# A change to a kernel

A Trainium2 kernel in raw Bass. Each change is traced through the code before it is run; then its result is given, and at the end why.

## The inputs

From the reference program:

~~~python
D_MODEL = 1024
BATCH = 1
SEQ = 256
DEPTH = 1
DEC_BATCH = 1
DEC_SEQ = 1024
PAST_LEN = 512
GRID_W = 64
HEAD_DIM = 128
N_HEADS = D_MODEL // HEAD_DIM
N_KV_HEADS = N_HEADS // 4
Q_BLOCK = 128
ROPE_THETA = 10000.0
ATTN_W = N_HEADS * HEAD_DIM
KV_W = N_KV_HEADS * HEAD_DIM
POOL_WINDOWS = (2, 4, 8, 16)
POOL_GROUPS = len(POOL_WINDOWS)
POOL_W = D_MODEL // 2
POOL_GC = POOL_W // POOL_GROUPS
IN_W = ATTN_W + 2 * KV_W + POOL_W + 2 * D_MODEL
N_EXP_GROUPS = 4
EXP_PER_GROUP = 4
N_EXPERTS = N_EXP_GROUPS * EXP_PER_GROUP
TOP_K = 2
D_EXPERT = 256
EPS = 1e-6
kernel_name = "hybrid_diffusion_prefix_gqa_pool_hiermoe_step"
_drawn_inputs = setup_inputs
def setup_inputs(seed: int = 0) -> dict:
    key = jax.random.key(seed)
    ks = jax.random.split(key, 26)
    f32 = jnp.float32
    nrm = lambda k, shape, s: jax.random.normal(k, shape, f32) * s
    return {
        'x_prompt': nrm(ks[0], (BATCH, SEQ, D_MODEL), 1.0),
        'x_sample': nrm(ks[1], (DEC_BATCH, DEC_SEQ, D_MODEL), 1.0),
        'cache_k': nrm(ks[2], (DEC_BATCH, DEPTH, PAST_LEN, N_KV_HEADS, HEAD_DIM), 1.0),
        'cache_v': nrm(ks[3], (DEC_BATCH, DEPTH, PAST_LEN, N_KV_HEADS, HEAD_DIM), 1.0),
        'c': nrm(ks[4], (DEC_BATCH, D_MODEL), 1.0),
        'c_ctx': nrm(ks[5], (D_MODEL,), 1.0),
        'norm1_g': 1.0 + nrm(ks[6], (DEPTH, D_MODEL), 0.02),
        'norm2_g': 1.0 + nrm(ks[7], (DEPTH, D_MODEL), 0.02),
        'w_ada': nrm(ks[8], (DEPTH, D_MODEL, 6 * D_MODEL), 0.5 * D_MODEL ** -0.5),
        'b_ada': nrm(ks[9], (DEPTH, 6 * D_MODEL), 0.02),
        'w_in': nrm(ks[10], (DEPTH, D_MODEL, IN_W), D_MODEL ** -0.5),
        'q_norm_g': 1.0 + nrm(ks[11], (DEPTH, HEAD_DIM), 0.02),
        'k_norm_g': 1.0 + nrm(ks[12], (DEPTH, HEAD_DIM), 0.02),
        'w_pool': nrm(ks[13], (DEPTH, POOL_GROUPS, POOL_GC, POOL_GC), POOL_GC ** -0.5),
        'pool_scale': 1.0 + nrm(ks[14], (DEPTH, POOL_W), 0.02),
        'w_branch_a': nrm(ks[15], (DEPTH, ATTN_W, D_MODEL), ATTN_W ** -0.5),
        'w_branch_b': nrm(ks[16], (DEPTH, POOL_W, D_MODEL), POOL_W ** -0.5),
        'w_out': nrm(ks[17], (DEPTH, D_MODEL, D_MODEL), D_MODEL ** -0.5),
        'w_router_group': nrm(ks[18], (DEPTH, D_MODEL, N_EXP_GROUPS), D_MODEL ** -0.5),
        'w_router_expert': nrm(ks[19], (DEPTH, D_MODEL, N_EXPERTS), D_MODEL ** -0.5),
        'w_exp_gate': nrm(ks[20], (DEPTH, N_EXPERTS, D_MODEL, D_EXPERT), D_MODEL ** -0.5),
        'w_exp_up': nrm(ks[21], (DEPTH, N_EXPERTS, D_MODEL, D_EXPERT), D_MODEL ** -0.5),
        'w_exp_down': nrm(ks[22], (DEPTH, N_EXPERTS, D_EXPERT, D_MODEL), D_EXPERT ** -0.5),
        'final_norm_g': 1.0 + nrm(ks[23], (D_MODEL,), 0.02),
    }
def setup_inputs(seed=0):
    import zlib
    import numpy as np
    out = dict(_drawn_inputs(seed))
    spreads = {}
    factors = {'cache_k': 8.0,
     'cache_v': 8.0,
     'norm1_g': 2.887,
     'norm2_g': 5.567,
     'q_norm_g': 8.0,
     'k_norm_g': 3.092,
     'pool_scale': 8.0,
     'final_norm_g': 2.902}
    for name, (base, spread) in spreads.items():
        noise = np.random.default_rng([zlib.crc32(name.encode()), seed]).standard_normal(out[name].shape)
        drawn = base * np.exp(spread * noise) if base else spread * noise
        out[name] = __import__('jax').numpy.asarray(drawn.astype(out[name].dtype))
    for name, factor in factors.items():
        out[name] = (out[name] * factor).astype(out[name].dtype)
    return out
~~~

## The kernel

This version passes the check below. Parts that the changes do not touch are left out, as marked.

~~~python
from collections import namedtuple
from contextlib import ExitStack
import numpy as np
import concourse.bass as bass
from concourse import mybir
ALU = mybir.AluOpType
ACT = mybir.ActivationFunctionType
AX = mybir.AxisListType
F32 = mybir.dt.float32
F32R = mybir.dt.float32r
I32 = mybir.dt.int32
P = 128
D = 1024
CTX, LAT, PAST = 256, 1024, 512
TOK = CTX + LAT
TILES = TOK // P
CTX_TILES = CTX // P
KC = D // P
# ... lines 19 to 27 left out
PAIR = 2 * P
QUAD = 32
N_ADA = 6 * D // PAIR
# ... lines 31 to 43 left out
class Tally:
    def __init__(self, eng, sem):
        self.eng, self.sem, self.n, self.extra = eng, sem, 0, 0
    def step(self, ins):
        ins.then_inc(self.sem, 1)
        self.n += 1
        self.eng.wait_ge(self.sem, self.extra + self.n)
    def enter(self, i, per):
        self.start, self.per, self.extra = self.n, per, i * per
# ... lines 53 to 55 left out
def build(nc, io, last_block=99):
    with ExitStack() as ctx:
        base = (nc.sbuf_base + 31) // 32 * 32
        def at(name, shape, dt, off):
            return nc.alloc_sbuf_tensor_at(name, shape, dt, offset=base + off)
# ... lines 61 to 65 left out
        KB = 1024
        RA, RHL, RKV, RW, RS, RC = 0, 40 * KB, 120 * KB, 176 * KB, 200 * KB, 205 * KB
# ... lines 68 to 76 left out
        cs = small("cs", [P, KC, 2])
        vecs = small("vecs", [P, 70])
        mods = small("mods", [P, 48, 2])
# ... lines 80 to 93 left out
        short_max_, short_nmax, short_sum, short_inv = (small(n, [P, GRP]) for n in ("short_max", "short_nmax", "short_sum", "short_inv"))
        h_hi = at("h_hi", [P, KC, TOK], F32R, RHL)
        h_lo = at("h_lo", [P, KC, TOK], F32R, RHL + 40 * KB)
# ... lines 97 to 102 stand in the diff
        w_hi = [at(f"w_hi{j}", [P, KC, P], F32R, RW + (8 + 8 * j) * KB) for j in range(2)]
        w_lo = [at(f"w_lo{j}", [P, KC, P], F32R, RW + (12 + 8 * j) * KB) for j in range(2)]
# ... lines 105 to 110 stand in the diff
        win = [at(f"win{j}", [P, XPW], F32, RA + 5376 * (2 + j)) for j in range(2)]
        icnt = at("icnt", [P, TOK], F32, RA + 5376 * 4)
        wpool = at("wpool", [P, 4, P], F32, RA + 27 * KB)
        gst = [at(f"gst{j}", [P, TOK], F32, RA + (30 + 5 * j) * KB) for j in range(2)]
        dpool = at("dpool", [P, 4, TOK], F32, RKV)
        qT = at("qT", [P, HEADS, TOK], F32, RA)
        cos = at("cos", [P, LAT], F32, RKV + 28 * KB)
        sin = at("sin", [P, LAT], F32, RKV + 32 * KB)
        rtmp = at("rtmp", [P, LAT], F32, RKV + 36 * KB)
        sq = [at(f"sq{j}", [P, TOK], F32, RKV + (40 + 5 * j) * KB) for j in range(2)]
        rsb = at("rsb", [P, TOK], F32, RKV + 50 * KB)
        kT_hi = at("kT_hi", [P, KV, KEYS], F32R, RKV)
        kT_lo = at("kT_lo", [P, KV, KEYS], F32R, RKV + 14 * KB)
        vals = at("vals", [P, KEY_TILES, KV * HD], F32, RKV + 28 * KB)
        kraw = [stage, at("kraw1", [P, TOK], F32, RKV + 40 * KB)]
        vraw = [stage, at("vraw1", [P, TOK], F32, RKV + 45 * KB)]
        kc_raw = at("kc_raw", [P, KV, PAST], F32, RKV + 50 * KB)
        gate_raw = at("gate_raw", [P, TOK], F32, RKV + 50 * KB)
        gst_late = [at(f"gst_late{j}", [P, TOK], F32, RW + (11 + 5 * j) * KB) for j in range(2)]
        sq_hi = at("sq_hi", [P, GRP, P], F32R, RW)
        sq_lo = at("sq_lo", [P, GRP, P], F32R, RW + 2 * KB)
# ... lines 132 to 138 stand in the diff
                  "s_q s_scored s_neg_max s_exped s_normed s_turned s_out_a s_out_d s_pv s_pv_out late_raw").split():
            s[n] = sem("b1_" + n)
        x_in = [sem(f"x_in{t}") for t in range(TILES)]
        ada_first = [sem(f"ada_first{b}") for b in range(8)]
        XP_PAIRS, GATE_PAIRS, Q_PAIRS = 2, 7, 4
        G0, Q0, K0, V0, L0 = 2, 9, 13, 14, 15
        N_PAIRS = 16
        def pass_wait(pool):
            pool.sem_inc(passed, 1)
# ... lines 148 to 161 left out
        with nc.Block() as block:
            @block.sync
            def _(sp):
                sp.dma_start(cc[:], io["cvec"]).then_inc(s["c_in"], 16)
                for t in range(TILES):
                    sp.dma_start(xt[:, t, :], io["x"][t]).then_inc(x_in[t], 16)
                    if t == 0:
                        sp.dma_start(ident[:], io["ident"]).then_inc(s["consts"], 16)
                    if t == 1:
                        sp.dma_start(vecs[:], io["vecs"]).then_inc(s["consts"], 16)
                for i, b in enumerate(FIRST):
                    if i >= 6:
                        sp.wait_ge(s["fa_mm"], i - 5)
# ... lines 175 to 180 stand in the diff
                def load_ada(n, j):
                    if isinstance(n, int) and n == 4:
# ... lines 183 to 192 stand in the diff
                    if c:
                        sp.wait_ge(s["xp_used"], c)
                    sp.dma_start(icnt[:], io["icnt"][c:c + 1, :].broadcast_to([P, TOK])).then_inc(s["icnt_in"], 16)
# ... lines 196 to 199 left out
                def store_gate(i, j):
                    sp.wait_ge(s[f"gate_r{j}"], i + 1)
                    sp.dma_start(io["gates"][bass.ds(2 * i + j, 1)].rearrange("o p n -> p (o n)"), gst[j][:]).then_inc(s[f"gate_st{j}"], 16)
                with sp.Fori(0, GATE_PAIRS - 1) as i:
                    load_w(i + G0 + 1)
# ... lines 205 to 211 left out
                for c in range(4):
                    sp.wait_ge(s["py_out"], 3 * (c + 1))
                    sp.dma_start(io["poolT"][c], sq[c % 2][:]).then_inc(s["py_st"], 16)
                    sp.wait_ge(s["py_st"], 16 * (c + 1))
                    if c == 0:
                        sp.wait_ge(s["d_done"], 4)
                        sp.dma_start(cos[:], io["cos"]).then_inc(s["rope"], 16)
                        sp.dma_start(sin[:], io["sin"]).then_inc(s["rope"], 16)
# ... lines 220 to 225 left out
                sp.wait_ge(s["rs_used"], 2 * Q_PAIRS + 2)
# ... lines 227 to 241 left out
            def _(pe):
                def turn_x(t):
                    pe.wait_ge(s["x_scaled"], t + 1)
                    if t == 0:
                        pe.wait_ge(s["consts"], 32)
                    if t >= X_BUFS:
                        pe.wait_ge(s["xT_outa"], t - X_BUFS + 1)
                        pe.wait_ge(s["xT_outd"], t - X_BUFS + 1)
# ... lines 250 to 252 left out
                    mm.then_inc(s["xT_ps"], 1)
                def vector_times(w):
                    for k in range(KC):
                        c = k % 4 * QUAD
                        mm = pe.matmul(psum[c:c + QUAD, ROWS_AT:ROWS_AT + PAIR], cs32[:, k, :], w[:, k, :], start=(k < 4), stop=(k >= 4))
                    return mm
                def turn_rows(rows):
                    for m in range(2):
                        mm = pe.matmul(psum[:, AUX[1] + 2 * m:AUX[1] + 2 * m + 2], rows[:, m * P:(m + 1) * P], sel[:, 0:2], start=True, stop=True)
                    return mm
                def first_ada(i):
                    pe.wait_ge(ada_first[i], 16)
                    pe.wait_ge(s["fa_rows"], i)
                    vector_times(ada_first_buf[i]).then_inc(s["fa_mm"], 1)
                def first_turn(i):
# ... lines 268 to 284 stand in the diff
                    pe.wait_ge(s[f"ps_free{j}"], n)
                    for k in range(KC):
                        mm = project_k(j, k)
                        if k in hooks:
                            hooks[k]()
                    mm.then_inc(s[f"mm{j}"], 1)
# ... lines 291 to 298 left out
                pe.wait_ge(s["c_silu"], 1)
                pe.wait_ge(s["xT_outa"], TILES)
                pe.wait_ge(s["xT_outd"], TILES)
# ... lines 302 to 305 left out
                def first_chunks(j, p):
                    for k in (2 * p, 2 * p + 1):
                        pe.wait_ge(s["h_hi_r"], k + 1)
                        pe.wait_ge(s["h_lo_r"], k + 1)
# ... lines 310 to 321 left out
                first_pair(3)
                first_chunks(0, 2)
                first_chunks(1, 2)
                first_chunks(0, 3).then_inc(s["mm0"], 1)
# ... lines 326 to 335 stand in the diff
                def pooled(c):
                    for q, (g, w) in enumerate(GROUPS):
                        n = 3 * c + q
                        if n >= 2:
                            pe.wait_ge(s["py_out"], n - 1)
                        pe.matmul(psum[:, AUX[n % 2]:AUX[n % 2] + w], wpool[:, c, :], dpool[:, c, g:g + w],
                                  start=True, stop=True).then_inc(s["py_ps"], 1)
                project(Q0, 0, hooks={2 * c: lambda c=c: pooled(c) for c in range(4)})
# ... lines 344 to 357 left out
                def hooks(n, j):
# ... lines 359 to 421 left out
            def _(act):
                def act_out(t):
                    act.wait_ge(s["xT_ps"], t + 1)
                    nc.scalar.copy(xnT[:, 0:4, t * P:(t + 1) * P],
                                   psum[:, (t % X_BUFS) * 1024:(t % X_BUFS) * 1024 + 512].rearrange("p (k n) -> p k n", n=P)).then_inc(s["xT_outa"], 1)
                act.wait_ge(s["c_in"], 16)
                act.wait_ge(s["eps_r"], 1)
                nc.scalar.activation(cs[:], cc[:], ACT.Sigmoid).then_inc(s["c_sig"], 1)
                for t in range(TILES):
                    act.wait_ge(x_in[t], 16)
                    if t:
                        act.wait_ge(s["x_ss"], t)
                    nc.scalar.activation(sq_junk[:], xt[:, t, :], ACT.Square, accum_out=ssq[:, t:t + 1]).then_inc(s["x_ss"], 1)
                    if t % 2:
                        act.wait_ge(s["x_ss"], t + 1)
                        h = slice(t - 1, t + 1)
                        nc.scalar.activation(rstd[:, h], ssq[:, h], ACT.Sqrt, bias=eps[:], scale=1.0 / D).then_inc(s["x_sq"], 1)
# ... lines 439 to 443 left out
                def split(n, j):
                    act.wait_ge(s["w_in0"], 16 * (n + 1))
# ... lines 446 to 449 left out
                for k in range(KC):
                    act.wait_ge(s["h_raw"], k + 1)
                    nc.scalar.copy(h_hi[:, k, :], xnT[:, k, :]).then_inc(s["h_hi_r"], 1)
                for n in range(XP_PAIRS):
                    for j in range(2):
                        split(n + 1, j)
                        act.wait_ge(s[f"mm{j}"], n + 1)
                        act.wait_ge(s["pad0"], 6)
                        if n:
                            act.wait_ge(s["d_done"], j + 1)
                        for (o, g, w) in XSEG:
                            ins = nc.scalar.copy(xpad[j][:, o:o + w], psum[:, par_sets[j] + g:par_sets[j] + g + w])
                            ins.then_inc(s["xp_in"], 1)
                        act.wait_ge(s["xp_in"], 2 * (2 * n + j + 1))
                        act.sem_inc(s[f"ps_free{j}"], 1)
                with act.Fori(0, GATE_PAIRS) as i:
                    for j in range(2):
                        act.wait_ge(s[f"mm{j}"], i + G0 + 1)
# ... lines 468 to 470 left out
                        act.sem_inc(s[f"ps_free{j}"], 1)
                        split(i + G0 + 1, j)
                for c in range(4):
                    for q, (g, w) in enumerate(GROUPS):
# ... lines 475 to 478 left out
                        nc.scalar.mul(sq[c % 2][:, g:g + w], psum[:, AUX[n % 2]:AUX[n % 2] + w],
                                      vecs[:, 66 + c:67 + c]).then_inc(s["py_out"], 1)
# ... lines 481 to 487 left out
                def root(n, j):
# ... lines 489 to 493 left out
                    act.wait_ge(s["rs_used"], 2 * n + j)
# ... lines 495 to 509 left out
                def v_rows(j):
# ... lines 511 to 516 left out
                    act.sem_inc(s[f"ps_free{j}"], 1)
# ... lines 518 to 520 left out
                def short_exp(z):
                    act.wait_ge(s["s_neg_max"], z + 1)
                    act.wait_ge(s["s_turned"], 2 * z)
                    for g in range(GRP):
                        nc.scalar.activation(sprob[:, g, :], psum[:, AUX[0] + CTX * g:AUX[0] + CTX * (g + 1)], ACT.Exp,
                                             bias=short_nmax[:, g:g + 1], scale=SCALE, accum_out=short_sum[:, g:g + 1]).then_inc(s["s_exped"], 1)
# ... lines 527 to 554 left out
                act.wait_ge(s["mm0"], L0 + 1)
# ... lines 556 to 567 left out
            def _(pool):
# ... lines 569 to 595 left out
                def short_split(z):
# ... lines 597 to 599 left out
                    else:
                        pool.wait_ge(s["w_lo1"], N_PAIRS)
# ... lines 602 to 611 left out
            def _(dve):
                own = Tally(dve, s["dve_c"])
                def inverse(r, a, t):
# ... lines 615 to 617 left out
                    own.step(nc.vector.tensor_scalar(t, t, -0.5, 1.5, ALU.mult, ALU.add))
# ... lines 619 to 621 left out
                dve.sem_inc(s["eps_r"], 1)
                own.step(nc.vector.memset(ones[:], 1.0))
                dve.wait_ge(s["c_sig"], 1)
# ... lines 625 to 630 stand in the diff
                def dve_out(t):
                    dve.wait_ge(s["xT_ps"], t + 1)
                    nc.vector.tensor_copy(xnT[:, 4:8, t * P:(t + 1) * P],
                                          psum[:, (t % X_BUFS) * 1024 + 512:(t % X_BUFS) * 1024 + 1024].rearrange("p (k n) -> p k n", n=P)).then_inc(s["xT_outd"], 1)
                def rows_out(j):
                    return nc.vector.tensor_copy(ada_rows[j][:], psum[:, ROWS_AT:ROWS_AT + PAIR])
                def turned_mods(c):
                    m = mods[:, c, :]
                    return nc.vector.tensor_tensor(m, psum[:, AUX[1]:AUX[1] + 4].rearrange("p (m q) -> p m q", m=2),
                                                   vecs[:, c].unsqueeze(2).broadcast_to([P, 2, 2]), ALU.add)
                def first_rows(i):
                    dve.wait_ge(s["fa_mm"], i + 1)
                    if i >= 2:
                        dve.wait_ge(s["fa_turn"], i - 1)
                    rows_out(i % 2).then_inc(s["fa_rows"], 1)
                def first_mods(i):
                    dve.wait_ge(s["fa_turn"], i + 1)
                    c = 2 * FIRST[i]
                    own.step(turned_mods(slice(c, c + 2)))
                    dve.sem_inc(s["fa_mods"], 1)
# ... lines 651 to 654 left out
                def modulate(k):
# ... lines 656 to 660 left out
                    ins.then_inc(s["h_raw"], 1)
                def low(k):
                    dve.wait_ge(s["h_hi_r"], k + 1)
                    nc.vector.tensor_tensor(h_lo[:, k, :], xnT[:, k, :], h_hi[:, k, :], ALU.subtract).then_inc(s["h_lo_r"], 1)
                for t in range(0, TILES, 2):
                    h = slice(t, t + 2)
                    dve.wait_ge(s["x_sq"], t // 2 + 1)
                    own.step(nc.vector.tensor_scalar(nsq[:, h], ssq[:, h], 1.0 / D, EPS, ALU.mult, ALU.add))
                    inverse(rstd[:, h], nsq[:, h], ntmp[:, h])
                    for u in (t, t + 1):
                        nc.vector.tensor_scalar(xt[:, u, :], xt[:, u, :], rstd[:, u:u + 1], None, ALU.mult).then_inc(s["x_scaled"], 1)
# ... lines 672 to 678 left out
                dve.wait_ge(s["xT_outa"], TILES)
                dve.wait_ge(s["xT_outd"], TILES)
# ... lines 681 to 686 left out
                        for i in (k + 2, k + 3):
                            first_rows(i)
                            first_mods(i)
# ... lines 690 to 710 stand in the diff
                    src = xpad[j]
                    lo, hi = 1, XPW
                    own.step(nc.vector.tensor_tensor(win[0][:, 1:XPW], src[:, 0:XPW - 1], src[:, 1:XPW], ALU.add))
                    src, sh = win[0], 1
                    for d in range(c):
                        dst = win[(d + 1) % 2]
                        lo, hi = lo + sh, hi - sh
                        own.step(nc.vector.tensor_tensor(dst[:, lo:hi], src[:, lo - sh:hi - sh], src[:, lo + sh:hi + sh], ALU.add))
                        src, sh = dst, 2 * sh
                    dve.wait_ge(s["icnt_in"], 16 * (c + 1))
# ... lines 721 to 725 left out
                    dve.sem_inc(s["xp_used"], 1)
                    for (o, g, w) in XSEG:
                        ins = nc.vector.tensor_tensor(dpool[:, c, g:g + w], dpool[:, c, g:g + w], xpad[j][:, o:o + w], ALU.subtract)
# ... lines 729 to 741 stand in the diff
                def norm_rope(n, j, dst_all, dst_parts):
                    dve.wait_ge(s["rt_sq"], 2 * n + j + 1)
                    own.step(nc.vector.tensor_scalar(nsq[:], psum[:, par_sets[j] + TOK:par_sets[j] + TOK + TILES], 1.0 / HD, EPS,
                                                     ALU.mult, ALU.add))
                    inverse(rt[:], nsq[:], ntmp[:])
                    dve.sem_inc(s["rt_r"], 1)
                    dve.wait_ge(s["rs_out"], 2 * (2 * n + j + 1))
                    is_k = isinstance(n, int)
                    own.step(nc.vector.scalar_tensor_tensor(out=dst_all, in0=psum[:, par_sets[j]:par_sets[j] + TOK],
                                                            scalar=vecs[:, 64 + int(is_k):65 + int(is_k)], in1=rsb[:], op0=ALU.mult, op1=ALU.mult))
                    dve.sem_inc(s[f"ps_free{j}"], 1)
                    dve.sem_inc(s["rs_used"], 1)
                    dve.sem_inc(s["q_raw"], 1)
# ... lines 755 to 757 left out
                    dve.sem_inc(s["q_sin"], 1)
                    dve.wait_ge(s["q_cos"], 2 * n + j + 1)
                    own.step(nc.vector.tensor_tensor(dst_parts(0, P), dst_parts(0, P), rtmp[:], ALU.add))
                dve.wait_ge(s["rope"], 32)
# ... lines 762 to 764 left out
                with dve.Fori(0, Q_PAIRS) as i:
                    own.enter(i, 24)
                    for j in range(2):
# ... lines 768 to 770 left out
                        dve.sem_inc(s["q_fin"], 1)
                    own.leave(Q_PAIRS)
                for j in range(2):
                    norm_rope(4, j, kraw[j][:], lambda a, b: kraw[j][a:b, CTX:TOK])
                    dve.sem_inc(s["k_fin"], 1)
# ... lines 776 to 780 left out
                def short_norm(z):
                    dve.wait_ge(s["s_exped"], GRP * (z + 1))
                    own.step(nc.vector.reciprocal(short_inv[:], short_sum[:]))
                    nc.vector.tensor_tensor(sprob[:], sprob[:], short_inv[:].unsqueeze(2).broadcast_to([P, GRP, CTX]), ALU.mult).then_inc(s["s_normed"], 1)
# ... lines 785 to 883 left out
        def over_units(eng, prologue, step, epilogue, own=None, per=0, merge_weights=lambda: None):
# ... lines 885 to 908 left out
        def routed(name, shape, dt=F32):
# ... lines 910 to 991 left out
        def over_experts(eng, step, own=None, per=0):
# ... lines 993 to 1022 left out
        with nc.Block() as block:
            @block.sync
            def _(sp):
                for q in range(2):
                    sp.dma_start(wb_raw[q][:], io["w_merge_b"][q]).then_inc(b_in[q], 16)
                for j in range(2):
                    sp.wait_ge(s[f"c_gate{j}"], 1)
                    sp.dma_start(io["gates"][2 * GATE_PAIRS + j], gst_late[j][:]).then_inc(s["c_st"], 16)
# ... lines 1031 to 1033 left out
                sp.dma_start(pool_raw[1][:], io["poolT"][1]).then_inc(loaded[1], 16)
                sp.wait_ge(s["a_zero"], 1)
                for t in range(TILES + 2):
                    sp.dma_start(io["y_sum"][t * P:(t + 1) * P, :], stage[:, 0:D]).then_inc(s["a_fill"], 16)
                sp.wait_ge(s["a_fill"], 16 * (TILES + 2))
                sp.dma_start(pool_raw[0][:], io["poolT"][0]).then_inc(loaded[0], 16)
                for b in range(3):
                    sp.wait_ge(s[f"a_turned{b}"], GRP * 15)
                for k in range(2, 4):
                    sp.dma_start(pool_raw[k][:], io["poolT"][k]).then_inc(loaded[k], 16)
                def load_gb(c):
                    sp.wait_ge(s["m_at_hi"], c + 1)
                    sp.wait_ge(s["m_at_lo"], c + 1)
                    sp.dma_start(merged[:, c, :], io["gates"][KC + c]).then_inc(landed[c], 16)
# ... lines 1048 to 1056 left out
                def load_ga(c):
                    if c:
                        sp.wait_ge(s["m_merged"], c)
                    sp.dma_start(stage[:], io["gates"][c]).then_inc(s["m_ga_in"], 16)
# ... lines 1061 to 1066 left out
                def store_h2(t):
                    sp.wait_ge(s["m_h2"], t + 1)
                    sp.dma_start(io["h2d"][t * P:(t + 1) * P, :], h2[t % 2][:]).then_inc(s[f"m_h2_st{t % 2}"], 16)
# ... lines 1070 to 1077 left out
                sp.dma_start(io["rows"][0:12 * KC, :], mrow[0][0:12 * KC, :]).then_inc(s["m_rows_st"], 16)
                sp.dma_start(io["rows"][12 * KC:14 * KC, :], mrow[1][0:2 * KC, :]).then_inc(s["m_rows_st"], 16)
# ... lines 1080 to 1124 left out
                def load_gu(e, q, c):
                    sp.wait_ge(s["e_gu"], 2 * e + c - 3)
                    sp.dma_start(gu_raw[q][:, c], w_gu[bass.ds(e, 1), :, c].rearrange("o p k n -> p (o k) n")).then_inc(s[f"e_gu_in{q}{c}"], 16)
                def load_dn(e, q):
                    sp.wait_ge(s["e_down"], 2 * e - 2)
                    sp.dma_start(dn_raw[q][:], w_dn[bass.ds(e, 1)].rearrange("o p k n -> p (o k) n")).then_inc(s[f"e_dn_in{q}"], 16)
                def step(e, q):
                    if more(e, 2):
                        load_gu(e + 2, q, 0)
                        load_gu(e + 2, q, 1)
                    if later(e, 1) and more(e, 1):
                        load_dn(e + 1, 1 - q)
# ... lines 1137 to 1143 left out
                sp.dma_start(final_g[:], io["final_g"].broadcast_to([P, D])).then_inc(s["f_final"], 16)
                sp.wait_ge(s["f_all"], 1)
                for t in range(TILES):
                    sp.dma_start(y[t][:], io["y_sum"][t * P:(t + 1) * P, :]).then_inc(landed[t], 16)
# ... lines 1148 to 1152 left out
            def _(pool):
# ... lines 1154 to 1166 left out
                def step(w, x, n, second=False):
                    if n is not None:
                        split(n, w)
                def merge_weights():
                    nc.gpsimd.memset(stage[:, 0:D], 0.0).then_inc(s["a_zero"], 1)
# ... lines 1172 to 1176 left out
                for j in range(2):
                    pool.wait_ge(s["r_x_row"], j + 1)
                    pass_wait(pool)
                    nc.gpsimd.indirect_dma_start(xg[j][0:T, :], None, io["h2d"], bass.IndirectOffsetOnAxis(x_row[j][0:T, :], 0)).then_inc(s[f"e_xg{j}"], 16)
# ... lines 1181 to 1188 left out
                def add_y(e, r):
# ... lines 1190 to 1192 left out
                    nc.gpsimd.indirect_dma_start(io["y_sum"], bass.IndirectOffsetOnAxis(y_row[r][0:T, :], 0), yst[r][0:T, :], None,
                                                 compute_op=ALU.add).then_inc(s[f"e_y_st{r}"], 16)
                def step(e, q):
                    if more(e, 2):
                        load_x(e + 2, 0)
                        load_x(e + 2, 1)
                    if later(e, 1):
                        add_y(e - 1, 0)
                        add_y(e - 1, 1)
# ... lines 1202 to 1292 left out
                def step(w, x, n, second=False):
                    for g in range(GRP):
                        block_(w, g)
                        if g < GRP - 1:
                            head(x, g + 1)
                    if n is not None:
                        head(n, 0)
                    tail(w)
# ... lines 1301 to 1456 left out
                def step(e, q):
                    if later(e, 2) and more(e, 1):
                        turn(e + 1, 0)
                    gate_up(e, q, 0)
                    if not later(e, 2):
                        turn(e + 1, 0)
                    if later(e, 1):
                        down(e - 1, 1 - q, 0)
                    if more(e, 1):
                        turn(e + 1, 1)
                    gate_up(e, q, 1)
                    if later(e, 1):
                        down(e - 1, 1 - q, 1)
# ... lines 1470 to 1516 left out
            def _(act):
# ... lines 1518 to 1536 left out
                def step(w, x, n, second=False):
                    for g in range(GRP):
                        high(w, 3 * g + 1)
                        high(w, 3 * g + 2)
                        if g < GRP - 1:
                            high(w, 3 * g + 3)
                            head(x, g + 1)
                        if second:
                            v_high(1, g)
                    row(w)
                    if n is not None:
                        head(n, 0)
                    high(x, 0)
# ... lines 1550 to 1660 left out
                def y_out(e, r):
# ... lines 1662 to 1665 left out
                    nc.scalar.mul(yst[r][0:T, :], psum[0:T, o:o + D], w_slot[0:T, bass.ds(2 * e + r, 1)]).then_inc(s["e_y"], 1)
                def step(e, q):
                    if later(e, 1) and more(e, 1):
                        x_high(e + 1, 1 - q, 0)
                    if more(e, 1):
                        gu_high(e + 1, 1 - q, 0)
                    from_low(e, 0)
                    if not later(e, 1):
                        x_high(1, 1, 0)
                        x_high(1, 1, 1)
                    sigmoid(e, 0)
                    hidden_high(e, q, 0)
                    if later(e, 1):
                        y_out(e - 1, 0)
                        if more(e, 1):
                            x_high(e + 1, 1 - q, 1)
                    if more(e, 1):
                        gu_high(e + 1, 1 - q, 1)
                    dn_high(e, q)
                    from_low(e, 1)
                    sigmoid(e, 1)
                    hidden_high(e, q, 1)
                    if later(e, 1):
                        y_out(e - 1, 1)
# ... lines 1690 to 1694 left out
                def body():
                    with act.Fori(0, SPARE) as i:
# ... lines 1697 to 1704 left out
                        nc.scalar.mul(yst[0][0:T, :], psum[0:T, Y_PS:Y_PS + D], w_slot[0:T, bass.ds(i + HOMES, 1)]).then_inc(s["o_y"], 1)
                    act.wait_ge(s["o_y"], SPARE)
                if_spare(act, body)
                act.sem_inc(s["f_clear"], 1)
                for t in range(TILES):
# ... lines 1710 to 1713 left out
                    nc.scalar.activation(junk[t % 2][:], total(t), ACT.Square, accum_out=ssq[:, t:t + 1]).then_inc(s["f_sq"], 1)
                    act.wait_ge(s["f_sq"], t + 1)
                    if t % 2:
                        nc.scalar.activation(rstd[:, t - 1:t + 1], ssq[:, t - 1:t + 1], ACT.Sqrt, bias=eps[:], scale=1.0 / D).then_inc(s["f_rt"], 1)
            @block.vector
            def _(dve):
# ... lines 1720 to 1750 left out
                def step(w, x, n, second=False):
                    for g in range(GRP):
                        low(w, 3 * g + 1)
                        if g < GRP - 1:
                            head(x, g + 1)
                        elif n is not None:
                            head(n, 0)
                        low(w, 3 * g + 2)
                        if g < GRP - 1:
                            low(w, 3 * g + 3)
                        if second:
                            v_low(1, g)
                    inverse_sums(x)
                    out(w)
                    low(x, 0)
# ... lines 1766 to 1789 left out
                dve.sem_inc(s["a_pv_out"], 1)
# ... lines 1791 to 1828 left out
                for c in range(KC - 1):
# ... lines 1830 to 1835 left out
                    dve.sem_inc(s["m_a_out"], 1)
                    tt(merged[:, c, :], merged[:, c, :], stage[:], ALU.add).then_inc(s["m_merged"], 1)
# ... lines 1838 to 1849 left out
                for q in range(2):
                    tt(w_scaled[:, q, :, :], w_route[:], m2[:, :, q:q + 1].broadcast_to([P, KC, NR]), ALU.mult).then_inc(s["m_w_scaled"], 1)
                rows = "p k n -> p (k n)"
                def add_out(t):
# ... lines 1854 to 1859 left out
                    dve.sem_inc(s["m_o_gated"], 1)
                    dve.wait_ge(landed[t], X_IN[t])
                    tt(x1[:, t, :], x1[:, t, :], h2[t % 2][:], ALU.add).then_inc(s["m_o_x1"], 1)
# ... lines 1863 to 1871 left out
                def modulate(t):
# ... lines 1873 to 1876 left out
                    tt(h2[t % 2][:], h2[t % 2][:], sh2_row[q][:].rearrange(rows), ALU.add).then_inc(s["m_h2"], 1)
# ... lines 1878 to 1902 left out
                dve.sem_inc(s["r_g_max"], 1)
# ... lines 1904 to 1914 left out
                dve.sem_inc(s["r_e_dif"], 1)
# ... lines 1916 to 1918 left out
                dve.sem_inc(s["r_mask"], 1)
# ... lines 1920 to 1957 left out
                for c in range(2):
# ... lines 1959 to 1961 left out
                    tt(hotB[:, h, :], posB[:, h].unsqueeze(2).broadcast_to(bb), tabs["col"][:, 0:T].unsqueeze(1).broadcast_to(bb), ALU.is_equal).then_inc(s["r_onehot"], 1)
                own.step(tt(hotW[:, :, 0, :], above[:], w_hi_top[:].unsqueeze(2).broadcast_to(ab), ALU.mult))
                tt(hotW[:, :, 1, :], above[:], w_lo_top[:].unsqueeze(2).broadcast_to(ab), ALU.mult).then_inc(s["r_onehot"], 1)
# ... lines 1965 to 1992 left out
                def hidden(e, c):
# ... lines 1994 to 1996 left out
                    tt(gu_s[c][:], products(c)[:, :, 0:2 * T], gu_x[c][:], ALU.add).then_inc(s["e_gu_s"], 1)
# ... lines 1998 to 2007 left out
                def step(e, q):
                    if later(e, 1) and more(e, 1):
                        x_low(e + 1, 1 - q, 0)
                    if more(e, 1):
                        gu_low(e + 1, 1 - q, 0)
                    if not later(e, 1):
                        x_low(1, 1, 0)
                        x_low(1, 1, 1)
                    hidden(e, 0)
                    hidden_low(e, q, 0)
                    if later(e, 1) and more(e, 1):
                        x_low(e + 1, 1 - q, 1)
                    if more(e, 1):
                        gu_low(e + 1, 1 - q, 1)
                    else:
                        dn_low(e, q)
                    hidden(e, 1)
                    hidden_low(e, q, 1)
                    if more(e, 1):
                        dn_low(e, q)
# ... lines 2028 to 2045 left out
                def join(t):
                    dve.wait_ge(s["f_gated"], t + 1)
                    tt(x1[:, t, :], x1[:, t, :], y[t][:], ALU.add).then_inc(s["f_summed"], 1)
# ... lines 2049 to 2105 left out
def layouts(a):
    c = np.ascontiguousarray
    pairs = lambda w: c(w.reshape(w.shape[0] // P, P, -1, PAIR).transpose(2, 1, 0, 3))
    columns = lambda w: c(w.reshape(w.shape[0] // P, P, -1, P).transpose(2, 1, 0, 3))
    cols = lambda v: v.reshape(-1, P).T
    order = [6, 7] + list(range(8, 15)) + [0, 1, 2, 3] + [4, 5] + [15]
    w_in = pairs(a["w_in"][0])[order]
    turns = [g * EPG + e for e in range(EPG) for g in range(EG)]
    cos, sin = rope_tables()
    return {
        "x": c(np.concatenate([a["x_prompt"][0], a["x_sample"][0]]).reshape(TILES, P, D)),
        "cvec": c(np.stack([cols(a["c_ctx"]), cols(a["c"][0])], axis=2)),
# ... lines 2118 to 2124 stand in the diff
        "route": route_tables(),
        "w_route": c(np.concatenate([a["w_router_group"][0], a["w_router_expert"][0]], axis=1).reshape(KC, P, NR).transpose(1, 0, 2)),
        "w_gu": c(np.stack([a["w_exp_gate"][0], a["w_exp_up"][0]], axis=2).reshape(NE, KC, P, 2, 2, P)[turns].transpose(0, 2, 4, 1, 3, 5).reshape(NE * P, -1)),
        "w_dn": c(a["w_exp_down"][0].reshape(NE, 2, P, D)[turns].transpose(0, 2, 1, 3).reshape(NE * P, -1)),
        "final_g": c(a["final_norm_g"][None, :]),
        "cache_k": c(a["cache_k"][0, 0].transpose(2, 1, 0)),
        "cache_v": c(a["cache_v"][0, 0].reshape(PAST // P, P, KV * HD).transpose(1, 0, 2)),
    }
def kernel(**inputs):
# ... lines 2134 to 2137 left out
    arrays = layouts({name: _np.asarray(a) for name, a in inputs.items()})
    nc = _bacc.Bacc("TRN2", target_bir_lowering=False, num_devices=1)
    f32 = _mybir.dt.float32
# ... lines 2141 to 2147 stand in the diff
    cache = [r[name].transpose(2, 0, 1).reshape(1, 1, CTX, KV, HD) for name in ("out_k", "out_v")]
    return r["y"][:CTX].reshape(1, CTX, D), r["y"][CTX:].reshape(1, LAT, D), cache[0], cache[1]
~~~

## The check

Each version is built for the chip and then run in the instruction-level simulator with its race detector on. The run must end, and the outputs must be finite and agree with the reference within bounds. A version can fail by a data race, a semaphore race, a deadlock, NaN or inf, wrong values, a read of memory that it has not written, or a refusal by the build. The simulator fills memory that was never written with NaN and refuses most reads of bytes that still belong to an earlier tile. The race detector takes semaphore waits and drains, with what follows from them, as order. Queue order serves between TensorE's matmuls and transposes, except in the row-tile case below; on another engine it does not order a compute instruction's write after an earlier compute instruction's read, whatever the distance. It also counts as data races, when nothing orders them, two engines on one PSUM bank and 32-partition quadrant, reads included; two matmuls from different row tiles of one tiling mode into one bank and quadrant; and two Pool instructions in which different Q7 cores both read or both write the same 16 partitions, the cores being counted from each operand's start partition. A wait on an engine's compute instruction covers its earlier compute instructions. Most reads of SBUF or PSUM bytes last written under another tensor's name are refused, padding included.

## Change 1, to the kernel above

~~~diff
--- before.py
+++ after.py
@@ -97,6 +97,9 @@
         xt = at("xt", [P, TILES, D], F32, RA)
         xnT = at("xnT", [P, KC, TOK], F32, RKV)
         ada = [at(f"ada{j}", [P, KC, PAIR], F32, RKV + (40 + 8 * j) * KB) for j in range(2)]
+        adaT = [at(f"adaT{j}", [P, 2, D], F32, RKV + (40 + 8 * j) * KB) for j in range(2)]
+        cs_rows = at("cs_rows", [P, 2, D], F32, RKV + 20 * KB)
+        ada_junk = at("ada_junk", [P, D], F32, RS)
         ada_raw = [at(f"ada_raw{j}", [P, KC, PAIR], F32, RHL + o * KB) for j, o in enumerate((20, 60, 30, 70))]
         ada_first_buf = ada + ada_raw + ada
         w_raw = at("w_raw", [P, KC, PAIR], F32, RW)
@@ -105,6 +108,8 @@
         stage = at("stage", [P, TOK], F32, RS)
         cs32 = at("cs32", [P, KC, QUAD], F32, RS)
         sel = at("sel", [P, QUAD], F32, RS + KB)
+        csq = at("csq", [P, 2, KC], F32, RS + KB + 128)
+        ada_sum = at("ada_sum", [P, 2, 2], F32, RS + 4 * KB)
         sq_junk = at("sq_junk", [P, D], F32, RHL)
         ada_rows = [at(f"ada_rows{j}", [P, PAIR], F32, RS + (2 + j) * KB) for j in range(2)]
         xpad = [at(f"xpad{j}", [P, XPW], F32, RA + 5376 * j) for j in range(2)]
@@ -132,7 +137,7 @@
         sprob = at("sprob", [P, GRP, CTX], F32, RW + 4 * KB)
         sprobT = [[at(f"sprobT{b}_{c}", [P, GRP * P], F32, (RS if b == 0 else RKV + 45 * KB) + 2 * c * KB) for c in range(2)] for b in range(2)]
         s = {}
-        for n in ("eps_r x_ss rs_used consts rope wpool_in icnt_in x_sq x_scaled xT_ps xT_outa xT_outd c_in c_sig c_silu fa_mm fa_rows fa_turn fa_mods ada_mm0 ada_mm1 ada_rows0 ada_rows1 ada_turn mods_r0 mods_r1 ada_in0 ada_in1 "
+        for n in ("eps_r x_ss csq_r csd_st csd_in rs_used consts rope wpool_in icnt_in x_sq x_scaled xT_ps xT_outa xT_outd c_in c_sig c_silu fa_mm fa_rows fa_turn fa_mods ada_mm0 ada_mm1 ada_in0 ada_in1 "
                   "mods_b h_raw h_hi_r h_lo_r w_in0 w_hi0 w_hi1 w_lo0 w_lo1 mm0 mm1 ps_free0 ps_free1 pad0 xp_in xp_used "
                   "d_done gate_r0 gate_r1 gate_st0 gate_st1 py_ps py_out py_st sq_r0 sq_r1 ss_mm rt_sq rt_r rs_mm rs_out q_raw q_sin q_cos q_fin "
                   "k_fin k_hi k_lo kout0 kout1 v_raw vout0 vout1 v_ps v_out_a v_out_d ck_in cache_in cache_hi cache_lo dve_c "
@@ -175,6 +180,9 @@
                     sp.dma_start(ada_first_buf[i][:], io["w_ada"][b]).then_inc(ada_first[i], 16)
                     if i == 1:
                         sp.dma_start(w_raw[:], io["w_in"][0]).then_inc(s["w_in0"], 16)
+                    if i == 5:
+                        sp.wait_ge(s["csq_r"], 1)
+                        sp.dma_start(io["csd"].rearrange("q (p k) -> p q k", p=P), csq[:]).then_inc(s["csd_st"], 16)
                 def load_w(n):
                     sp.wait_ge(s["w_lo1"], n)
                     sp.dma_start(w_raw[:], io["w_in"][bass.ds(n, 1)].rearrange("o p k n -> p (o k) n")).then_inc(s["w_in0"], 16)
@@ -183,10 +191,13 @@
                         sp.wait_ge(s["fa_mm"], 7 + j)
                     else:
                         sp.wait_ge(s[f"ada_mm{j}"], n - 4)
-                    sp.dma_start(ada[j][:], io["w_ada"][bass.ds(2 * n + j, 1)].rearrange("o p k n -> p (o k) n")).then_inc(s[f"ada_in{j}"], 16)
+                    sp.dma_start(adaT[j][:], io["w_adaT"][bass.ds(2 * n + j - 8, 1)].rearrange("o p m k -> p (o m) k")).then_inc(s[f"ada_in{j}"], 16)
                 load_w(1)
                 load_ada(4, 0)
                 load_ada(4, 1)
+                sp.wait_ge(s["csd_st"], 16)
+                sp.wait_ge(s["h_lo_r"], KC)
+                sp.dma_start(cs_rows[:], io["csd"].rearrange("(o q) k -> o q k", o=1).broadcast_to([P, 2, D])).then_inc(s["csd_in"], 16)
                 sp.wait_ge(s["xT_ps"], TILES)
                 sp.dma_start(wpool[:], io["w_pool"]).then_inc(s["wpool_in"], 16)
                 for c in range(4):
@@ -268,17 +279,6 @@
                     pe.wait_ge(s["fa_rows"], i + 1)
                     pe.wait_ge(s["fa_mods"], i)
                     turn_rows(ada_rows[i % 2]).then_inc(s["fa_turn"], 1)
-                def ada_block(n, j):
-                    pe.wait_ge(s[f"ada_in{j}"], 16 * (n - 3))
-                    if j:
-                        pe.wait_ge(s["ada_rows0"], n - 3)
-                    else:
-                        pe.wait_ge(s["ada_rows1"], n - 3)
-                    vector_times(ada[j]).then_inc(s[f"ada_mm{j}"], 1)
-                def ada_turn(n, j):
-                    pe.wait_ge(s[f"ada_rows{j}"], n - 3 + j)
-                    pe.wait_ge(s[f"mods_r{1 - j}"], n - 3)
-                    turn_rows(ada_rows[j]).then_inc(s["ada_turn"], 1)
                 def project(n, j, hooks={}):
                     pe.wait_ge(s[f"w_hi{j}"], n + 1)
                     pe.wait_ge(s[f"w_lo{j}"], n + 1)
@@ -326,10 +326,10 @@
                 first_chunks(1, 3).then_inc(s["mm1"], 1)
                 for n in range(1, XP_PAIRS):
                     for j in range(2):
-                        project(n, j, hooks={4: lambda: ada_block(4, j), 7: lambda: ada_turn(4, j)})
+                        project(n, j)
                 with pe.Fori(0, GATE_PAIRS) as i:
                     for j in range(2):
-                        project(i + G0, j, hooks={4: lambda: ada_block(i + 5, j), 7: lambda: ada_turn(i + 5, j)})
+                        project(i + G0, j)
                 pe.wait_ge(s["wpool_in"], 16)
                 pe.wait_ge(s["d_done"], 4)
                 pe.wait_ge(s["mods_b"], 1)
@@ -625,6 +625,7 @@
                 own.step(nc.vector.tensor_tensor(cs[:], cs[:], cc[:], ALU.mult))
                 own.step(nc.vector.memset(cs32[:], 0.0))
                 own.step(nc.vector.tensor_copy(cs32[:, :, 0:2], cs[:]))
+                nc.vector.tensor_copy(csq[:], cs[:].rearrange("p k q -> p q k")).then_inc(s["csq_r"], 1)
                 dve.wait_ge(s["consts"], 32)
                 own.step(nc.vector.reduce_sum(sel[:], ident[:].rearrange("p (j r) -> p r j", r=QUAD), AX.X))
                 dve.sem_inc(s["c_silu"], 1)
@@ -690,21 +691,22 @@
                 def norm_gain(m, a, g):
                     own.step(nc.vector.tensor_scalar(m[:], mods[:, a:a + KC, :], 1.0, None, ALU.add))
                     own.step(nc.vector.tensor_tensor(m[:], m[:], vecs[:, g:g + KC].unsqueeze(2).broadcast_to([P, KC, 2]), ALU.mult))
-                def loop_rows(n, j):
-                    dve.wait_ge(s[f"ada_mm{j}"], n - 3)
-                    rows_out(j).then_inc(s[f"ada_rows{j}"], 1)
-                def loop_mods(n, j):
-                    dve.wait_ge(s["ada_turn"], 2 * (n - 4) + j + 1)
-                    own.step(turned_mods(bass.ds(4 * n + 2 * j, 2)))
-                    dve.sem_inc(s[f"mods_r{j}"], 1)
+                def ada_block(n, j):
+                    dve.wait_ge(s[f"ada_in{j}"], 16 * (n - 3))
+                    for m in range(2):
+                        for q in range(2):
+                            own.step(nc.vector.scalar_tensor_tensor(ada_junk[:], adaT[j][:, m, :], 1.0, cs_rows[:, q, :], ALU.mult, ALU.mult,
+                                                                    accum_out=ada_sum[:, m, q:q + 1]))
+                    dve.sem_inc(s[f"ada_mm{j}"], 1)
+                    c = bass.ds(4 * n + 2 * j, 2)
+                    own.step(nc.vector.tensor_tensor(mods[:, c, :], ada_sum[:], vecs[:, c].unsqueeze(2).broadcast_to([P, 2, 2]), ALU.add))
                 dve.wait_ge(s["xT_ps"], TILES)
                 for j in range(2):
                     for a, b in ((0, PADW), (PADW + CTX, 3 * PADW + CTX), (XPW - PADW, XPW)):
                         nc.vector.memset(xpad[j][:, a:b], 0.0).then_inc(s["pad0"], 1)
                 dve.wait_ge(s["pad0"], 6)
                 dve.wait_ge(s["h_lo_r"], KC)
-                dve.sem_inc(s["ada_rows1"], 1)
-                dve.sem_inc(s["mods_r1"], 1)
+                dve.wait_ge(s["csd_in"], 16)
                 for c in range(4):
                     j = c % 2
                     dve.wait_ge(s["xp_in"], 2 * (c + 1))
@@ -729,13 +731,11 @@
                         own.step(ins)
                     dve.sem_inc(s["d_done"], 1)
                     if c in (1, 2):
-                        loop_rows(4, c - 1)
-                        loop_mods(4, c - 1)
+                        ada_block(4, c - 1)
                 with dve.Fori(0, GATE_PAIRS) as i:
-                    own.enter(i, 2)
+                    own.enter(i, 10)
                     for j in range(2):
-                        loop_rows(i + 5, j)
-                        loop_mods(i + 5, j)
+                        ada_block(i + 5, j)
                     own.leave(GATE_PAIRS)
                 norm_gain(m2, 4 * KC, 56)
                 dve.sem_inc(s["mods_b"], 1)
@@ -2118,7 +2118,8 @@
         "vecs": c(np.concatenate([cols(a["b_ada"][0]), cols(a["norm1_g"][0]), cols(a["norm2_g"][0]), cols(a["q_norm_g"][0]),
                                   cols(a["k_norm_g"][0]), cols(a["pool_scale"][0])], axis=1)),
         "ident": np.eye(P, dtype=np.float32),
-        "w_ada": pairs(a["w_ada"][0]), "w_in": c(w_in),
+        "w_ada": c(pairs(a["w_ada"][0])[:8]), "w_in": c(w_in),
+        "w_adaT": c(a["w_ada"][0].reshape(KC, P, N_ADA, 2, P).transpose(2, 4, 3, 1, 0).reshape(N_ADA, P, 2, D)[8:]),
         "w_merge_a": columns(a["w_branch_a"][0]), "w_merge_b": columns(a["w_branch_b"][0]), "w_out": c(a["w_out"][0].reshape(KC, P, D)),
         "w_pool": c(a["w_pool"][0].transpose(1, 0, 2)),
         "icnt": inverse_counts(), "cos": cos, "sin": sin,
@@ -2141,7 +2142,7 @@
     io = {name: nc.dram_tensor("in_" + name, a.shape, f32, kind="ExternalInput").ap() for name, a in arrays.items()}
     for name, shape in (("y", (TOK, D)), ("out_k", (KV, HD, CTX)), ("out_v", (KV, HD, CTX))):
         io[name] = nc.dram_tensor(name, shape, f32, kind="ExternalOutput").ap()
-    for name, shape in (("gates", (2 * KC, P, TOK)), ("poolT", (4, P, TOK)), ("rows", (14 * KC, P)), ("h2d", (TOK, D)), ("y_sum", (TOK + 2 * P, D))):
+    for name, shape in (("gates", (2 * KC, P, TOK)), ("poolT", (4, P, TOK)), ("rows", (14 * KC, P)), ("csd", (2, D)), ("h2d", (TOK, D)), ("y_sum", (TOK + 2 * P, D))):
         io[name] = nc.dram_tensor(name, shape, f32).ap()
     build(nc, io)
     r = _run(nc, [{"in_" + name: a for name, a in arrays.items()}], core_ids=[0]).results[0]
~~~

### Trace

1. Hunks in order.
- Allocations: `adaT` (RKV+40/48 KB, 8 KB each), `cs_rows` (RKV+20 KB, 8 KB), `ada_junk` (RS, 4 KB), `csq` (RS+1 KB+128, 64 B), `ada_sum` (RS+4 KB, 16 B).
- Semaphores: `csq_r csd_st csd_in` in; `ada_rows0/1 ada_turn mods_r0/1` out.
- SP: stores `csq` to `csd` at i == 5, loads `adaT` instead of `ada`, and broadcasts `csd` into `cs_rows`.
- PE: `ada_block`, `ada_turn` and their hooks go.
- DVE: `csq` copy; new `ada_block` with four accumulating products and one add; two preset increments removed; `own.enter(i, 10)`.
- Host: `w_ada` cut to 8 blocks, `w_adaT` added, DRAM scratch `csd` (2, 1024).

2. Values: does the row order of `csd` match that of `w_adaT`? `csq[p,q,k] = cs[p,k,q]`, the silu of feature k·128+p. The store view `"q (p k) -> p q k"` puts it at position p·8+k. `w_adaT` is reshaped to (k, p, block, m, col), then `transpose(2, 4, 3, 1, 0)` gives (block, col, m, p, k), and the flat D index is p·8+k. The orders agree. The output column lands on the partition, and `mods[:, 4n+2j+m]` is chunk 2·block+m for block 2n+j, as `vecs` orders `b_ada` through `cols`. The bias operand keeps its earlier form.

3. Block indices. n = 4 reads `2n+j-8` = 0 and 1; n = 11 reads 14 and 15. `[8:]` of 24 leaves 16 blocks, so every index is in range. `w_ada[:8]` serves `FIRST`; its list is left out, but `ada_first` has `range(8)`, and the `ada_block` calls cover blocks 8 to 23, so the first eight are 0 to 7.

4. `csq`: who writes it and when is it read? The DVE `tensor_copy(csq...)` reads `cs` after `own.step` on the product, and increments `csq_r` on the instruction itself. SP waits `csq_r` for 1 before the store. `sel` occupies RS+1024 to RS+1152, and `csq` runs from 1152 to 1216; `ada_rows0` starts at 2048. No overlap there. Could SP hang at i == 5? `csq_r` needs `c_sig`, which needs `c_in`, the first DMA issued. It does not need blocks 6 or 7, so this wait ends.

5. `csd` through DRAM. The load stands behind `sp.wait_ge(s["csd_st"], 16)`, the full count of the only DMA on that semaphore. The Trainium skill, on DMA, says the full increment means the data has landed. All 2·128·8 elements are written, so nothing unwritten is read.

6. `cs_rows` against `xnT`. `xnT` covers RKV to RKV+40 KB, so the load overwrites chunks from k = 4 on. Its last readers are the ACT `copy(h_hi...)` and the DVE `low(k)`. SP waits `h_lo_r` for KC; each `low(k)` first waits `h_hi_r` for k+1. Both readers are therefore behind the load. Below, `dpool` takes 4·1280·4 = 20480 bytes and ends exactly at RKV+20 KB; above, `cos` begins at RKV+28 KB. `kT_lo` (RKV+14 to 28 KB) later covers `cs_rows`, but `kT_hi` and `kT_lo` belong to the K phase, which follows `k_fin` on DVE for new keys. The cache-key writers are left out; `kT_hi` overlaps `dpool`, read by matmuls issued after `mods_b`.

7. `ada_junk` covers `cs32`, `sel`, `csq` and `ada_rows`. Does PE still read those? `vector_times` and `turn_rows` now run only for the eight first blocks. DVE passes `fa_turn` for i+1 in each `first_mods`, so after i = 7 both the matmuls and the turns are complete. `csq`'s reader is the store; DVE waits `csd_in`, which follows `csd_st`. `stage` uses RS only later, from the K and V phase on, on the printed lines. `ada_sum`, RS+4096 to RS+4112, is clear of `ada_junk`.

8. `adaT` reuse. The first loads wait `fa_mm` for 7 and 8, the matmuls that read `ada[0]` and `ada[1]` as entries 6 and 7 of `ada_first_buf`. For n = 5, j = 0 the load waits `ada_mm0` for 1. That increment is a sequencer one, so does it mark completion? Every product goes through `own.step`, which waits for the instruction's own semaphore, so the reads have ended. DVE's waits are 16 at n = 4, 32 at n = 5, 128 at n = 11; each j has one load in flight. These match eight loads.

9. Afterwards `sq` and `rsb` take RKV+40 KB onward. The first `sq` write on printed lines is ACT's `mul` from pooled matmuls; PE waits `mods_b` before those, and DVE increments `mods_b` after the gate loop and the `norm_gain` steps. The DVE reads of `adaT` are closed by that chain.

10. Tally. One `ada_block` has 4 products plus 1 add, 5 steps; two give 10 per trip, as `own.enter(i, 10)` states. Outside the loop `step` counts itself. Each product ends before the next overwrites `ada_junk`, and the add reads a finished `ada_sum`, all four columns written under that name.

11. Operand legality. `adaT` and `cs_rows` slices are [P, 1024] SBUF inputs from partition 0, so their quadrants agree; 1.0 is an immediate. Positional order matches the keywords in `norm_rope`. The accumulator is fp32 [P, 1]. Does `accum_out` add, with op1 = mult? The Trainium skill does not say for this instruction. The source reads as a plain sum of products; a product reduction would give wrong values. This stays the main doubt.

12. Removed waits. PE's waits on `ada_rows*` and `mods_r*` go with their matmuls; the printed `project` keeps `w_hi`, `w_lo` and `ps_free`. The last DVE read of `AUX[1]` before `pooled` is `first_mods(7)`, and `pooled` comes behind `mods_b`. The removed presets served only the deleted waits. No printed line uses the deleted names.

13. Deadlock. `ada_mm0` now needs DVE to reach c = 1, which needs `icnt_in` at 32, a load behind `xp_used`. At the SP's new `h_lo_r` wait, DVE needs only the first blocks, already issued, to finish `low`; `load_w(1)` depends on the first split. Where `load_ada(5, j)` stands is left out (lines 196 to 199 or 205 to 211). For j = 0 it would be served from c = 1 on: `icnt` for c = 1 is issued first, and DVE then runs `ada_block(4, 0)`. `ada_mm1` was already tied to DVE's c = 1 through `ada_rows0`; it is now tied to c = 2. No cycle shows on the printed lines.

14. Weighing: layout, counts, regions and orders close. The riskiest new access is the `cs_rows` load over `xnT`, closed by `sp.wait_ge(s["h_lo_r"], KC)`. Remaining doubts are the reduction meaning of `accum_out` and the hidden place of the next `adaT` loads. The forecast is a pass.

Verdict before the run: it passes the check (chance of passing: 83 in 100).

### Result

The version passed the check. It also gave the right result on a Trainium2 chip.

## Why change 1 passed

A near version failed with a data race:

~~~text
RaceCondition: Single-core race (core 0)
WRITE(sq0_113) without proper synchronization with prior op READ(adaT0_79) which is DVE instruction #210, but this WRITE is only synchronized with DVE instructions through #207.
[cut]
~~~

From that version to this one:

~~~diff
--- before.py
+++ after.py
@@ -139,5 +139,5 @@
         s = {}
         for n in ("eps_r x_ss csq_r csd_st csd_in rs_used consts rope wpool_in icnt_in x_sq x_scaled xT_ps xT_outa xT_outd c_in c_sig c_silu fa_mm fa_rows fa_turn fa_mods ada_mm0 ada_mm1 ada_in0 ada_in1 "
-                  "h_raw h_hi_r h_lo_r w_in0 w_hi0 w_hi1 w_lo0 w_lo1 mm0 mm1 ps_free0 ps_free1 pad0 xp_in xp_used "
+                  "mods_b h_raw h_hi_r h_lo_r w_in0 w_hi0 w_hi1 w_lo0 w_lo1 mm0 mm1 ps_free0 ps_free1 pad0 xp_in xp_used "
                   "d_done gate_r0 gate_r1 gate_st0 gate_st1 py_ps py_out py_st sq_r0 sq_r1 ss_mm rt_sq rt_r rs_mm rs_out q_raw q_sin q_cos q_fin "
                   "k_fin k_hi k_lo kout0 kout1 v_raw vout0 vout1 v_ps v_out_a v_out_d ck_in cache_in cache_hi cache_lo dve_c "
@@ -333,4 +333,5 @@
                 pe.wait_ge(s["wpool_in"], 16)
                 pe.wait_ge(s["d_done"], 4)
+                pe.wait_ge(s["mods_b"], 1)
                 def pooled(c):
                     for q, (g, w) in enumerate(GROUPS):
@@ -738,4 +739,5 @@
                     own.leave(GATE_PAIRS)
                 norm_gain(m2, 4 * KC, 56)
+                dve.sem_inc(s["mods_b"], 1)
                 def norm_rope(n, j, dst_all, dst_parts):
                     dve.wait_ge(s["rt_sq"], 2 * n + j + 1)
~~~

The easiest break is the reuse of RKV+40 KB. `adaT0` occupies RKV+40 to 48 KB and `sq[0]` RKV+40 to 45 KB, and the change makes DVE itself read `adaT` in all seven trips of the gate loop. ACT writes `sq[c % 2]` from the results of `pooled`.

What orders the two is `pe.wait_ge(s["mods_b"], 1)` before `pooled`, met by `dve.sem_inc(s["mods_b"], 1)` after `norm_gain(m2, 4 * KC, 56)`. Each product goes through `own.step`, whose `wait_ge` holds DVE until that instruction has finished, so the increment covers every `adaT` read.

The near version lacks both lines. Of the three waits printed just before `pooled`, PE then keeps `wpool_in` and `d_done` for 4, which DVE signals before the gate loop. The message fits: the write to `sq0_113` is ordered behind DVE through #207, while the `adaT0_79` read is #210. That #210 is a product of `ada_block` inside the gate loop is likely; the message gives no source line.

The deciding rule is the checker's: a write on one engine needs a wait that covers another engine's earlier read of the same bytes. The message states it, and the code supplies the wait. The Trainium skill likewise says the engines run in parallel and are ordered only through semaphores. The near version on a chip: not run.

The trace in hindsight. Step 6 has two slips. `cs_rows` at RKV+20 to 28 KB covers only chunk 4 of `xnT` and the first 3 KB of chunk 5, since a chunk takes 5 KB. Its sentence on the readers is also turned round: the load stands behind both readers, which is what the `h_lo_r` wait gives. Step 9 decided it: it names the chain from the `adaT` reads through `mods_b` and the pooled matmuls to the `sq` write. The near run confirms that this chain carries the order. Step 14 nevertheless called the `cs_rows` load the riskiest access; no shown run takes that load's wait away.

Recounted and right: 5 steps per block and 10 per trip, waits of 16, 32 and 128, `adaT` blocks 0 to 15.

The pass settles the doubt of step 11, that `accum_out` sums, and that of step 13, the unseen place of the next `adaT` loads. Left-out lines also lie under step 3 (the list `FIRST`), step 6 (cache-key writers) and step 9 (the ACT wait before its `mul`).

To carry over. When reads of a buffer move from one engine to another, check that the wait guarding the next tensor at that address follows the new reader's last instruction. Here `d_done` came before the gate loop's `adaT` reads, and only `mods_b` came after them.
